# A change to a kernel

A Trainium2 kernel in raw Bass. Each change is traced through the code before it is run; then its result is given, and at the end why.

## The inputs

From the reference program:

~~~python
D_MODEL = 2048
BATCH = 1
SEQ = 256
DEPTH = 2
FFN_HIDDEN = ((8 * D_MODEL + 3 * 256 - 1) // (3 * 256)) * 256
SC_WIDTH = D_MODEL // 2
SC_KERNEL = 3
DN_HEADS = 8
DN_HEAD_DIM = 128
DN_WIDTH = DN_HEADS * DN_HEAD_DIM
DN_CONV = 4
DN_CHUNK = 64
HY_WIDTHS = [SC_WIDTH, SC_WIDTH, SC_WIDTH, 3 * DN_WIDTH, DN_WIDTH, DN_HEADS, DN_HEADS]
HY_COLS = sum(HY_WIDTHS)
NSA_HEADS = 16
NSA_KV_HEADS = 4
NSA_HEAD_DIM = 128
NSA_KV_WIDTH = NSA_KV_HEADS * NSA_HEAD_DIM
CMP_BLOCK = 32
CMP_STRIDE = 16
CMP_HIDDEN = 2 * NSA_HEAD_DIM
SEL_BLOCK = 64
N_SELECT = 16
WINDOW = 512
SEL_Q_BLOCK = 16
WIN_Q_BLOCK = 128
NSA_WIDTHS = [NSA_HEADS * NSA_HEAD_DIM] + [NSA_KV_WIDTH] * 6 + [3 * NSA_HEADS]
NSA_COLS = sum(NSA_WIDTHS)
ATTN_SCALE = NSA_HEAD_DIM ** -0.5
ROPE_THETA = 10000.0
LN_EPS = 1e-5
NORM_EPS = 1e-6
NEG_INF = -1e30
DEEPNORM_ALPHA = (2 * DEPTH) ** 0.25
DEEPNORM_BETA = (8 * DEPTH) ** -0.25
N_EVEN = (DEPTH + 1) // 2
N_ODD = DEPTH // 2
~~~

The reference program's inputs, by name, type and shape:

~~~text
x: float32 [1, 256, 2048]
positions: int32 [1, 256]
ln_mix_g: float32 [2, 2048]
ln_mix_b: float32 [2, 2048]
ln_ffn_g: float32 [2, 2048]
ln_ffn_b: float32 [2, 2048]
ffn_w_in: float32 [2, 2048, 11264]
ffn_w_out: float32 [2, 5632, 2048]
hy_w_in: float32 [1, 2048, 7184]
sc_conv_w: float32 [1, 3, 1024]
dn_conv_w: float32 [1, 4, 3072]
dn_a_log: float32 [1, 8]
dn_dt_bias: float32 [1, 8]
dn_norm_w: float32 [1, 128]
hy_w_out: float32 [1, 2048, 2048]
nsa_w_in: float32 [1, 2048, 5168]
cmp_pos_k: float32 [1, 32, 128]
cmp_w1_k: float32 [1, 4096, 256]
cmp_w2_k: float32 [1, 256, 128]
cmp_pos_v: float32 [1, 32, 128]
cmp_w1_v: float32 [1, 4096, 256]
cmp_w2_v: float32 [1, 256, 128]
nsa_w_out: float32 [1, 2048, 2048]
~~~

## The kernel

This version passes the check below. Parts that the changes do not touch are left out, as marked.

~~~python
from contextlib import ExitStack
import numpy as np
import concourse.bass as bass
from concourse import mybir
F32 = mybir.dt.float32
F32R = mybir.dt.float32r
I32 = mybir.dt.int32
ALU = mybir.AluOpType
ACT = mybir.ActivationFunctionType
AX = mybir.AxisListType
ds = bass.ds
P = 128
D = 2048
KT = D // P
SEQ = 256
NT = SEQ // P
DEPTH = 2
FFN = ((8 * D + 3 * 256 - 1) // (3 * 256)) * 256
FT = FFN // P
CH = 512
# ... lines 21 to 23 left out
NH, NG = 16, 4
HPG = NH // NG
DH = 128
CMPB, STRIDE = 32, 16
NCMP = SEQ // STRIDE - CMPB // STRIDE + 1
NCG = NCMP * NG
CMPH = 2 * DH
ALPHA = (2 * DEPTH) ** 0.25
# ... lines 32 to 39 left out
RAW_SLOTS, HL_SLOTS = 4, 4
# ... lines 41 to 44 left out
class Plan:
    def __init__(self):
        self.slab, self.chunk = {}, {}
        s = c = 0
# ... lines 49 to 55 stand in the diff
            s, c = s + slabs, c + chunks
def trunk(nc, x_in, positions, ln_mix_g, ln_mix_b, ln_ffn_g, ln_ffn_b, ffn_w_in, ffn_w_out,
# ... lines 58 to 61 left out
    S, C = plan.slab, plan.chunk
    ctx = ExitStack()
    with ctx:
        def sem(name):
            return ctx.enter_context(nc.semaphore(name))
# ... lines 67 to 74 left out
        w_hi = sb("w_hi", [P, HL_SLOTS, 1024], F32R)
        w_lo = sb("w_lo", [P, HL_SLOTS, 1024], F32R)
        xt_at = place[0]
        xt_hi = sb("xt_hi", [P, KT, SEQ], F32R)
        xt_lo = sb("xt_lo", [P, KT, SEQ], F32R)
        x = sb("x", [P, NT, D])
        a_hi = sb("a_hi", [P, 4, SEQ], F32R)
        a_lo = sb("a_lo", [P, 4, SEQ], F32R)
        big_at = place[0]
        big = sb("big", [P, 12288])
        yt = sb("yt", [P, KT, SEQ])
        gb_at = place[0]
        gb = sb("gb", [P, 2, D])
        ident = sb("ident", [P, P])
# ... lines 89 to 92 left out
        lnT = sb("lnT", [P, 2, KT])
        stats = sb("stats", [P, NT, 4, 6])
        mv = sb("mv", [P, NT, 2])
        rstd = sb("rstd", [P, NT])
        nmr = sb("nmr", [P, NT])
        eps_ln = sb("eps_ln", [P, 1])
# ... lines 99 to 102 left out
        used = 0
# ... lines 104 to 135 left out
        used = 0
        qT = part(NH * SEQ, "p (h t) -> p h t", h=NH)
        ksT = part(2 * NG * SEQ, "p (b h t) -> p b h t", b=2, h=NG)
        gates_out = ksT[:, 0, 0, :]
        vs = part(2 * NT * 512, "p (b t n) -> p b t n", b=2, t=NT)
        kcT = part(2 * NG * SEQ, "p (b h t) -> p b h t", b=2, h=NG)
        kcmpT = part(64)
        vcmp = part(NG * DH, "p (g d) -> p g d", g=NG)
# ... lines 144 to 166 left out
        gates = sm[:, 8:14, :].rearrange("p a b -> p (a b)").rearrange("p (t n) -> p t n", t=NT)
# ... lines 168 to 171 left out
        bank = [ctx.enter_context(nc.psum_tensor(f"bank{n}", [P, 512], F32)) for n in range(8)]
        def pair(c):
            return bank[2 * (c % 2)], bank[2 * (c % 2) + 1]
        slab_in = [sem(f"slab_in{n}") for n in range(RAW_SLOTS)]
        w_hi_ready, w_lo_ready = sem("w_hi_ready"), sem("w_lo_ready")
        half_used = sem("half_used")
        a_hi_ready, a_lo_ready = sem("a_hi_ready"), sem("a_lo_ready")
        pair_free = [sem(f"pair_free{n}") for n in range(2)]
        sp_ready = [sem(f"sp_ready{n}") for n in range(4)]
        sp_free = [sem(f"sp_free{n}") for n in range(4)]
        x_in_sem, small_in, nsa_in, w2_in = sem("x_in_sem"), sem("small_in"), sem("nsa_in"), sem("w2_in")
        gb_in, out_done = sem("gb_in"), sem("out_done")
        consts, pool_chain, x_scaled = sem("consts"), sem("pool_chain"), sem("x_scaled")
        dve, act_done = sem("dve"), sem("act_done")
        var_ready, std_ready, nmr_ready, x_normed = sem("var_ready"), sem("std_ready"), sem("nmr_ready"), sem("x_normed")
# ... lines 187 to 193 stand in the diff
        def pair(c):
            return bank[2 * (c % 2)], bank[2 * (c % 2) + 1]
        K, n_uses = {}, 0
        def uses(names):
            nonlocal n_uses
            for name in names:
                K[name] = n_uses
                n_uses += 1
# ... lines 202 to 213 left out
        for t in range(NT):
# ... lines 215 to 217 left out
            uses([("v", t, hh) for hh in range(2)])
# ... lines 219 to 227 stand in the diff
            uses([("q", 2 * g + a) for a in range(2)])
            for t in range(NT):
# ... lines 230 to 246 stand in the diff
        def hands(names):
# ... lines 248 to 259 left out
        def _(sp):
# ... lines 261 to 272 left out
            def chunk(s, w, col, i=None, per=0):
                for quad in range(4):
                    slab(s + quad, cols(w, quad, col), as_in, i, per)
            def outer(name, w, n):
                with sp.Fori(0, n // 4) as i:
                    for j in range(4):
                        slab(S[name] + j, w[ds(i * 512 + j * P, P), :], lambda v: v, i, 4)
            def ffn(name, layer):
                w = ffn_w_in[layer]
                for j in range(2):
                    chunk(S[name] + 4 * j, w, slice(j * FFN, j * FFN + CH))
                with sp.Fori(0, 5) as i:
                    for n in range(4):
                        chunk(S[name] + 8 + 4 * n, w, ds(i * 2 * CH + (n // 2 + 1) * CH + (n % 2) * FFN, CH), i, 16)
                outer("fout" + name[-1], ffn_w_out[layer], FT)
# ... lines 288 to 300 left out
            outer("out0", hy_w_out[0], KT)
# ... lines 302 to 307 stand in the diff
                        small("gates", w)
                for b, w1 in enumerate((cmp_w1_k, cmp_w1_v)):
# ... lines 310 to 326 stand in the diff
                return ap.rearrange("(a n) -> a n", a=1).to_broadcast([P, n])
            count = [0]
            def own(ins):
                count[0] += 1
                ins.then_inc(pool_chain, 1)
                pool.wait_ge(pool_chain, count[0])
# ... lines 333 to 355 left out
            def layer_norm(n, g, b):
                pool.wait_ge(gb_free, n + 1)
                if n:
                    pool.wait_ge(x_scaled, NT * n)
# ... lines 360 to 375 stand in the diff
                    for m, v, fill in ((neg_cmp, 0.0, NEG), (ok_cmp, 1.0, 0.0)):
# ... lines 377 to 384 left out
                for b, p in enumerate((cmp_pos_k, cmp_pos_v)):
                    pool.dma_start(posT[:, b, :], p).then_inc(nsa_in, 16)
            layer_norm(1, ln_ffn_g[0], ln_ffn_b[0])
            if stop != "l0":
                for b, w in enumerate((cmp_w2_k, cmp_w2_v)):
# ... lines 390 to 396 stand in the diff
            return raw[:, h // 2 % RAW_SLOTS, h % 2 * 1024:h % 2 * 1024 + 1024], h % HL_SLOTS
# ... lines 398 to 400 left out
        def _(act):
            h_next = [0]
            def halves(count, i=None, per=0):
                for _ in range(count):
                    h = h_next[0]
                    if h >= 2 * total_slabs:
                        return
                    src, slot = half_of(h)
                    if h % 2 == 0:
                        act.wait_ge(slab_in[h // 2 % RAW_SLOTS], at(16 * (h // 2 // RAW_SLOTS + 1), i, 2 * per))
                    if h >= HL_SLOTS:
                        act.wait_ge(half_used, at(h - HL_SLOTS + 1, i, per))
                    act.activation(w_hi[:, slot, :], src, ACT.Copy).then_inc(w_hi_ready, 1)
                    h_next[0] += 1
# ... lines 415 to 418 left out
            def chunk_in(c, i=None, per=0):
                act.wait_ge(half_used, at(chunk_end[c], i, 16 * per))
# ... lines 421 to 438 stand in the diff
                    act.wait_ge(half_used, at(2 * (S[name] + kt) - 6, i, 8))
                    col = kt if i is None else ds(i * 4 + kt, 1)
                    s_ = src[:, col, :]
                    act.activation(a_hi[:, kt % 4, :], s_, ACT.Copy).then_inc(a_hi_ready, 1)
                def quad(kt, i=None):
                    for j in range(4):
                        if kt + j + 1 < n:
                            split(kt + j + 1, i)
                        halves(2 if kt + j < n - 2 or i is not None else n - 1 - kt - j, i, 8)
# ... lines 448 to 469 stand in the diff
                def gate(c, n, i=None):
# ... lines 471 to 475 left out
                    ins.then_inc(pair_free[c % 2], 1)
                def put_hT(k, f, i=None):
                    for a in range(2):
                        act.wait_ge(sp_ready[(k + a) % 4], at((k + a) // 4 + 1, i, 1))
                        col = slice(f + 2 * a, f + 2 * a + 2) if i is None else ds(i * 8 + f + 2 * a, 2)
# ... lines 481 to 487 stand in the diff
                    for n in range(2):
# ... lines 489 to 595 left out
            for t in range(NT):
                for hh in range(2):
                    put(("v", t, hh), tiles_of(t, hh)[5])
                for hh in range(2):
                    n_ss += 1
                    act.wait_ge(for_act, n_ss)
                    done(act.activation(sm[:, 11, 4 * hh:4 * hh + 4], sm[:, 10, 4 * hh:4 * hh + 4], ACT.Sqrt,
                                        bias=eps_nm[:, :], scale=1.0 / DH))
                for hh in range(2):
                    put(("y", t, hh), yt[:, 8 + 4 * hh:12 + 4 * hh, t * P:(t + 1) * P])
            for hh in range(2):
# ... lines 607 to 615 stand in the diff
                act.wait_ge(for_act, 15)
                for r, n in ((slice(0, P), slice(0, 2)), (slice(0, NCG), slice(2, 3))):
                    m = 2 if n.start == 0 else 1
                    half_n = DH // 2
                    sv = sinb[r] if m == 2 else sinc[r].rearrange("p (t n) -> p t n", t=1)
# ... lines 621 to 627 stand in the diff
                    c = C["gates"]
                    act.activation(gates_out, chunk_in(c)[0][:, 0:SEQ], ACT.Copy).then_inc(pair_free[c % 2], 1)
                halves(8)
                if n:
                    wait_sp(act, ("gates",))
                    act.activation(gates, last_cols(("gates",), 3 * NH), ACT.Sigmoid).then_inc(sp_free[K[("gates",)] % 4], 1)
# ... lines 634 to 640 left out
            def put_hT(name):
                wait_sp(act, name)
                act.activation(cmp_hT[:, :, 0:NCG], sp_bank(name)[:, 0:128].rearrange("p (k n) -> p k n", k=2)[:, :, 0:NCG],
                               ACT.Copy).then_inc(sp_free[K[name] % 4], 1)
            for b in range(2):
# ... lines 646 to 653 left out
                act.activation(cmp_h[0:NCG], sums, ACT.Gelu_apprx_tanh).then_inc(pair_free[c % 2], 1)
            n_for = [15]
            def rope_stage(c):
                b = chunk_in(c)
                act.wait_ge(for_act, n_for[0])
                for t in range(NT):
# ... lines 660 to 686 stand in the diff
            def exps(g, t):
# ... lines 688 to 731 left out
            for t in range(NT):
# ... lines 733 to 741 stand in the diff
            n_own, n_pe, n_act = [0], [0], [0]
            def own(ins, i=None, per=0):
                n_own[0] += 1
                ins.then_inc(dve, 1)
                dv.wait_ge(dve, at(n_own[0], i, per))
# ... lines 747 to 750 left out
            def mark():
                marks[0] += 1
                return dv.memset(sm[:, 0, marks[0] % 16:marks[0] % 16 + 1], 0.0)
# ... lines 754 to 757 left out
            def halves(count, i=None, per=0):
                for _ in range(count):
                    h = h_next[0]
                    if h >= 2 * total_slabs:
                        return
                    src, slot = half_of(h)
                    dv.wait_ge(w_hi_ready, at(h + 1, i, per))
                    dv.tensor_tensor(w_lo[:, slot, :], src, w_hi[:, slot, :].bitcast(F32), ALU.subtract)\
                      .then_inc(w_lo_ready, 1)
                    h_next[0] += 1
# ... lines 768 to 774 left out
            def chunk_in(c, i=None, per=0):
                dv.wait_ge(half_used, at(chunk_end[c], i, 16 * per))
                return pair(c)
            def chunk_staged(c, i=None, per=0):
                dv.wait_ge(pair_free[c % 2], at(c // 2 + 1, i, per))
            def bc(ap, n):
                return ap.unsqueeze(1).to_broadcast([ap.shape[0], n, ap.shape[-1]])
# ... lines 782 to 813 stand in the diff
                    dv.wait_ge(a_hi_ready, at(A0[name] + kt + 1, i, 4))
                    col = kt if i is None else ds(i * 4 + kt, 1)
                    s_ = src[:, col, :]
                    dv.tensor_tensor(a_lo[:, kt % 4, :], s_, a_hi[:, kt % 4, :].bitcast(F32), ALU.subtract)\
                      .then_inc(a_lo_ready, 1)
                def quad(kt, i=None):
                    for j in range(4):
                        if kt + j + 1 < n:
                            split(kt + j + 1, i)
                        halves(2 if kt + j < n - 2 or i is not None else n - 1 - kt - j, i, 8)
# ... lines 824 to 869 stand in the diff
                def up(c, k, first, i=None):
                    chunk_staged(c - 1, i, 2)
                    b = chunk_in(c, i, 2)
                    if not first:
                        for a in range(2):
                            dv.wait_ge(sp_ready[(k - 2 + a) % 4], at((k - 2 + a) // 4 + 1, i, 1))
# ... lines 876 to 889 stand in the diff
# ... lines 890 to 992 left out
                to_pe(dv.tensor_tensor(T, bc(ident[:, :], 4), over(beta[:, heads_of(t, hh)], P), ALU.mult), ("rows", t, hh))
# ... lines 994 to 1004 left out
                sp_out(dv.tensor_tensor(AT, sp4(("kk", t, hh)), Dt, ALU.mult), ("kk", t, hh))
# ... lines 1006 to 1073 left out
                wait_sp(dv, ("y", 1, hh))
# ... lines 1075 to 1088 stand in the diff
                for a in range(n.start, n.stop):
# ... lines 1090 to 1146 left out
            def rope(c):
# ... lines 1148 to 1157 left out
                dv.tensor_tensor(rope_a, rope_a, rope_b, ALU.add).then_inc(for_pe, 1)
            def put_T(k, dst):
                for a in range(2):
                    dv.wait_ge(sp_ready[(k + a) % 4], (k + a) // 4 + 1)
                    dv.tensor_copy(dst(a), bank[4 + (k + a) % 4][:, :].rearrange("p (h t) -> p h t", h=2)).then_inc(sp_free[(k + a) % 4], 1)
            for b in range(2):
                halves(8)
                if b == 0:
# ... lines 1166 to 1174 stand in the diff
            def before(g, t):
# ... lines 1176 to 1224 left out
            for g in range(NG):
# ... lines 1226 to 1242 left out
                if n:
                    rope(C["q"] + g + 1)
# ... lines 1245 to 1254 stand in the diff
            def sp_use(name, i=None, per=0):
                k = K[name]
                if k >= 4:
                    pe.wait_ge(sp_free[k % 4], at(k // 4, i, per // 4))
                return bank[4 + k % 4]
            def sp_done(ins, name):
                ins.then_inc(sp_ready[K[name] % 4], 1)
            def handed(name):
                pe.wait_ge(for_pe, FP[name])
            def used(ins, h=None):
                ins.then_inc(half_used, 1)
            def passes(dst, l_hi, l_lo, r_hi, r_lo, start, stop, shared=False):
                pe.matmul(dst, l_hi, r_hi, start=start, stop=False, skip_group_check=shared)
# ... lines 1268 to 1279 stand in the diff
                        for t in range(NT):
                            ins = pe.transpose(b[:, a * SEQ + t * P:a * SEQ + (t + 1) * P],
                                               x[:, t, (2 * u + a) * P:(2 * u + a + 1) * P], ident[:, :])
# ... lines 1283 to 1289 stand in the diff
                    for kk in range(2):
                        kt = 4 * quad + 2 * hf + kk
                        cols = slice(kk * CH, (kk + 1) * CH)
# ... lines 1293 to 1305 left out
            def chunk(s, c, by_token, i=None, per=0, between=None, m=None, after=None):
                if c >= 2:
                    pe.wait_ge(pair_free[c % 2], at(c // 2, i, per // 2))
                b = pair(c)
                if between:
                    after = {2: between}
                for quad in range(4):
                    slab_in_chunk(s, quad, b, by_token, i, 4 * per, m, after)
# ... lines 1314 to 1332 left out
            def outer(name, n, layer):
# ... lines 1334 to 1356 left out
                with pe.Fori(0, n // 4 - 2) as i:
                    for kt in range(4, 8):
# ... lines 1359 to 1369 stand in the diff
                def hidden_T(pair_no, n_h, i=None):
                    pe.wait_ge(hid_ready, at(n_h, i, 2))
                    for a in range(2):
                        name = ("ffn", layer, 2 * pair_no + a)
                        b = sp_use(name, i, 4)
                        for f in range(2):
                            for t in range(NT):
# ... lines 1377 to 1384 stand in the diff
                        chunk(s0 + 12 + 8 * n, c0 + 3 + 2 * n, True, i, 4)
                hidden_T(10, n_hid + 11)
# ... lines 1387 to 1393 stand in the diff
            chunk(S["z1"], C["z1"], True, between=lambda: small_T("ba", C["ba"], ba_out))
# ... lines 1395 to 1457 left out
            for t in range(NT):
# ... lines 1459 to 1475 left out
                for hh in range(2):
# ... lines 1477 to 1488 stand in the diff
            def hidden_T(name, c):
                pe.wait_ge(pair_free[c % 2], c // 2 + 1)
# ... lines 1491 to 1550 left out
            def first():
                keys_cmp_T()
                hidden_T(("vh",), C["w1"] + 1)
            def second():
# ... lines 1555 to 1563 stand in the diff
                v = slice(t * P, (t + 1) * P)
# ... lines 1565 to 1615 left out
            for g in range(NG):
# ... lines 1617 to 1627 left out
                else:
                    for stage in stages.values():
# ... lines 1630 to 1636 stand in the diff
        'nsa_w_in', 'cmp_pos_k', 'cmp_w1_k', 'cmp_w2_k', 'cmp_pos_v', 'cmp_w1_v', 'cmp_w2_v', 'nsa_w_out']
# ... lines 1638 to 1665 left out
~~~

## The check

Each version is built for the chip and then run in the instruction-level simulator with its race detector on. The run must end, and the outputs must be finite and agree with the reference within bounds. A version can fail by a data race, a semaphore race, a deadlock, NaN or inf, wrong values, a read of memory that it has not written, or a refusal by the build. The simulator fills memory that was never written with NaN and refuses most reads of bytes that still belong to an earlier tile. The race detector takes semaphore waits and drains, with what follows from them, as order. Queue order serves between TensorE's matmuls and transposes, except in the row-tile case below; on another engine it does not order a compute instruction's write after an earlier compute instruction's read, whatever the distance. It also counts as data races, when nothing orders them, two engines on one PSUM bank and 32-partition quadrant, reads included; two matmuls from different row tiles of one tiling mode into one bank and quadrant; and two Pool instructions in which different Q7 cores both read or both write the same 16 partitions, the cores being counted from each operand's start partition. A wait on an engine's compute instruction covers its earlier compute instructions. Most reads of SBUF or PSUM bytes last written under another tensor's name are refused, padding included.

## Change 1, to the kernel above

~~~diff
--- before.py
+++ after.py
@@ -49,7 +49,7 @@
         for name, slabs, chunks in (
             ("z0", 4, 1), ("ba", 1, 1), ("z1", 4, 1), ("qkv", 24, 6), ("sc", 24, 6), ("out0", 16, 0),
             ("ffn0", 88, 22), ("fout0", FT, 0),
-            ("kc", 4, 1), ("gates", 1, 1), ("vc", 4, 1), ("w1", 8, 2), ("kv", 16, 4), ("q", 16, 4), ("out1", 16, 0),
+            ("vs", 4, 1), ("kc", 4, 1), ("gates", 1, 1), ("vc", 4, 1), ("w1", 8, 2), ("kv", 12, 3), ("q", 16, 4), ("out1", 16, 0),
             ("ffn1", 88, 22), ("fout1", FT, 0),
         ):
             self.slab[name], self.chunk[name] = s, c
@@ -187,7 +187,7 @@
         xt_hi_ready, xt_lo_ready = sem("xt_hi_ready"), sem("xt_lo_ready")
         stage_free, silu_done = sem("stage_free"), sem("silu_done")
         hid_ready = sem("hid_ready")
-        first_whole = sem("first_whole")
+        bank_whole, xT_ready, yt_by_act, yt_by_dve = sem("bank_whole"), sem("xT_ready"), sem("yt_by_act"), sem("yt_by_dve")
         ident_ready, out_ready = sem("ident_ready"), sem("out_ready")
         for_act, for_pe, from_act, gb_free = sem("for_act"), sem("for_pe"), sem("from_act"), sem("gb_free")
         block = ctx.enter_context(nc.Block())
@@ -219,9 +219,7 @@
             for hh in range(2):
                 uses([("o", t, hh)] + [("s", hh)] * (t == 0))
             uses([("y", t, hh) for hh in range(2)])
-        uses([("xT", 1, u) for u in range(8)])
         uses([("ffn", 0, n) for n in range(2 * FFN // CH)])
-        uses([("xT", 2, u) for u in range(8)])
         uses([("gates",), ("kh",), ("kcmp",), ("kcmpT",), ("vh",), ("vcmp",)])
         uses([("kv", b, a) for b in range(2) for a in range(2)])
         for g in range(NG):
@@ -230,17 +228,24 @@
                 uses([("c", g, t)] + [("s", g, t, b, k) for b in range(2) for k in range(t + 1)])
                 uses([("cT", g, t)] + [("pT", g, t, b, k) for b in range(2) for k in range(t + 1)])
                 uses([("co", g, t)] + [("po", g, t, b) for b in range(2)] + [("oT", g, t)])
-        uses([("xT", 3, u) for u in range(8)])
         uses([("ffn", 1, n) for n in range(2 * FFN // CH)])
         def sp_bank(name):
             return bank[4 + K[name] % 4]
         def wait_sp(eng, name, i=None, per=0):
             eng.wait_ge(sp_ready[K[name] % 4], at(K[name] // 4 + 1, i, per // 4))
+        HEAD = ("ffn0", "vs", "ffn1")
+        def turned_bank(n, t, q):
+            c = C[HEAD[n]]
+            return bank[4 + q] if t else pair(c + 1)[q % 2]
+        def feature(t, q):
+            return slice(4 * q, 4 * q + 4), slice(t * P, (t + 1) * P)
+        def turn_no(n, t, q):
+            return 8 * n + 4 * t + q + 1
         def wait_sp_read(eng, name):
             eng.wait_ge(sp_free[K[name] % 4], K[name] // 4 + 1)
         chunk_end = {}
-        for name, m in (("ba", 0), ("z0", 1), ("z1", 1), ("qkv", 6), ("sc", 6), ("ffn0", 22), ("gates", 0), ("kc", 1), ("vc", 1), ("w1", 2),
-                        ("kv", 4), ("q", 4), ("ffn1", 22)):
+        for name, m in (("ba", 0), ("z0", 1), ("z1", 1), ("qkv", 6), ("sc", 6), ("ffn0", 22), ("vs", 1), ("gates", 0), ("kc", 1), ("vc", 1), ("w1", 2),
+                        ("kv", 3), ("q", 4), ("ffn1", 22)):
             for n in range(m or 1):
                 chunk_end[C[name] + n] = 2 * S[name] + (8 * (n + 1) if m else 2)
         FP, n_fp = {}, 0
@@ -302,6 +307,7 @@
             ffn("ffn0", 0)
             if stop != "l0":
                 w = nsa_w_in[0]
+                chunk(S["vs"], w, slice(3072 + CH, 3072 + 2 * CH))
                 for b, name in enumerate(("kc", "vc")):
                     chunk(S[name], w, slice(2048 + b * CH, 2048 + (b + 1) * CH))
                     if b == 0:
@@ -310,17 +316,17 @@
                     for q in range(4):
                         slab(S["w1"] + 4 * b + q, w1[0][q * 1024:(q + 1) * 1024, :].rearrange("(l p) n -> p l n", p=P),
                              lambda v: v.rearrange("p (l n) -> p l n", l=8))
-                for n in range(4):
-                    chunk(S["kv"] + 4 * n, w, slice(3072 + n * CH, 3072 + (n + 1) * CH))
+                for n, col in enumerate((0, 2, 3)):
+                    chunk(S["kv"] + 4 * n, w, slice(3072 + col * CH, 3072 + (col + 1) * CH))
                 for j in range(4):
                     chunk(S["q"] + 4 * j, w, slice(j * CH, (j + 1) * CH))
                 outer("out1", nsa_w_out[0], KT)
                 ffn("ffn1", 1)
-            for n in range(2 * NT):
+            pieces = [(0, slice(0, D // 2)), (0, slice(D // 2, D))] + [(1, slice(c * CH, (c + 1) * CH)) for c in range(4)]
+            for n, (t, col) in enumerate(pieces):
                 sp.wait_ge(out_ready, n + 1)
-                rows, col = slice(n // 2 * P, (n // 2 + 1) * P), slice(n % 2 * D // 2, (n % 2 + 1) * D // 2)
-                sp.dma_start(out[0, rows, col], x[:, n // 2, col]).then_inc(out_done, 16)
-            sp.wait_ge(out_done, 16 * 2 * NT)
+                sp.dma_start(out[0, t * P:(t + 1) * P, col], x[:, t, col]).then_inc(out_done, 16)
+            sp.wait_ge(out_done, 16 * len(pieces))
         @block.gpsimd
         def _(pool):
             def bcast(ap, n):
@@ -360,16 +366,6 @@
                 for a, v in enumerate((g, b)):
                     pool.dma_start(gb[:, a, :], bcast(v, D)).then_inc(gb_in, 16)
                 pool.dma_start(lnT[:, :, :], ln_by_feature[:, n, :, :]).then_inc(gb_in, 16)
-                pool.wait_ge(gb_in, 48 * (n + 1))
-                last = 2 * DEPTH - 1 if stop != "l0" else 1
-                if n < last:
-                    for bk in range(4):
-                        wait_sp(pool, ("xT", n + 1, 4 + bk))
-                else:
-                    return
-                for t in range(NT):
-                    own(pool.tensor_tensor(x[:, t, :], x[:, t, :], gb[:, 0, :], ALU.mult))
-                    pool.tensor_tensor(x[:, t, :], x[:, t, :], gb[:, 1, :], ALU.add).then_inc(x_scaled, 1)
             layer_norm(0, ln_mix_g[0], ln_mix_b[0])
             if stop != "l0":
                 for t in range(NT):
@@ -390,7 +386,7 @@
                     pool.dma_start(w2[:, b, :, :], w[0].rearrange("(k p) n -> p k n", p=P)).then_inc(w2_in, 16)
                 layer_norm(2, ln_mix_g[1], ln_mix_b[1])
                 layer_norm(3, ln_ffn_g[1], ln_ffn_b[1])
-        total_slabs = S["kc"] if stop == "l0" else S["fout1"] + FT
+        total_slabs = S["vs"] if stop == "l0" else S["fout1"] + FT
         LEAD = 3
         A0 = {"out0": 0, "fout0": KT, "out1": KT + FT, "fout1": 2 * KT + FT}
         def half_of(h):
@@ -421,18 +417,11 @@
                 return pair(c)
             def split_xt(m):
                 for q in range(4):
-                    if m == 0:
-                        for u in (2 * q, 2 * q + 1):
-                            wait_sp(act, ("xT", m, u))
-                            ins = act.activation(xt_hi[:, 2 * u:2 * u + 2, :], sp_bank(("xT", m, u))[:, :].rearrange("p (a t) -> p a t", a=2),
-                                                 ACT.Copy)
-                        ins.then_inc(xt_hi_ready, 1)
-                        continue
                     for u in (2 * q, 2 * q + 1):
-                        wait_sp_read(act, ("xT", m, u))
-                    act.activation(xt_hi[:, 4 * q:4 * q + 4, :], yt[:, 4 * q:4 * q + 4, :], ACT.Copy).then_inc(xt_hi_ready, 1)
-                    if q < LEAD - 1:
-                        halves(1)
+                        wait_sp(act, ("xT", m, u))
+                        ins = act.activation(xt_hi[:, 2 * u:2 * u + 2, :], sp_bank(("xT", m, u))[:, :].rearrange("p (a t) -> p a t", a=2),
+                                             ACT.Copy)
+                    ins.then_inc(xt_hi_ready, 1)
             def outer(name, n):
                 src = outer_src(name)
                 def split(kt, i=None):
@@ -448,22 +437,44 @@
                 split(0)
                 loop_over(n // 4 - 1, 8, lambda i: quad(0, i))
                 quad(n - 4)
-            def ln(n, last=False):
-                def normalise(t):
-                    act.wait_ge(nmr_ready, NT * n + t + 1)
-                    m = 4 if t else 1
-                    for c in range(m):
-                        if c == 2:
-                            halves(1)
-                        v = x[:, t, c * D // m:(c + 1) * D // m]
-                        act.activation(v, v, ACT.Identity, bias=nmr[:, t:t + 1], scale=rstd[:, t:t + 1]).then_inc(x_normed, 1)
-                for t in range(NT):
-                    act.wait_ge(var_ready, NT * n + t + 1)
-                    act.activation(rstd[:, t:t + 1], mv[:, t, 1:2], ACT.Sqrt, bias=eps_ln[:, :]).then_inc(std_ready, 1)
-                    if t == 0 and not last:
-                        normalise(0)
-                if not last:
-                    normalise(1)
+            n_yt = [0]
+            def root(n, t):
+                act.wait_ge(var_ready, NT * n + t + 1)
+                act.activation(rstd[:, t:t + 1], mv[:, t, 1:2], ACT.Sqrt, bias=eps_ln[:, :]).then_inc(std_ready, 1)
+            def normalise(n, t):
+                act.wait_ge(nmr_ready, NT * n + t + 1)
+                for c in range(2):
+                    v = x[:, t, c * D // 2:(c + 1) * D // 2]
+                    act.activation(v, v, ACT.Identity, bias=nmr[:, t:t + 1], scale=rstd[:, t:t + 1]).then_inc(x_normed, 1)
+            def turned_hi(n, t, q):
+                kts, tok = feature(t, q)
+                if q % 2:
+                    act.wait_ge(xT_ready, turn_no(n, t, q))
+                    src = turned_bank(n, t, q)
+                    for a in range(4):
+                        kt = 4 * q + a
+                        ins = act.activation(yt[:, kt, tok], src[:, a * P:(a + 1) * P], ACT.Identity,
+                                             bias=lnT[:, 1, kt:kt + 1], scale=lnT[:, 0, kt:kt + 1])
+                    n_yt[0] += 1
+                    ins.then_inc(yt_by_act, 1)
+                    act.wait_ge(yt_by_act, n_yt[0])
+                else:
+                    act.wait_ge(yt_by_dve, 4 * n + 2 * t + q // 2 + 1)
+                act.activation(xt_hi[:, kts, tok], yt[:, kts, tok], ACT.Copy).then_inc(xt_hi_ready, 1)
+            def ln(n):
+                root(n, 0)
+                normalise(n, 0)
+                act.wait_ge(gb_in, 48 * (n + 1))
+                halves(2)
+                turned_hi(n, 0, 0)
+                turned_hi(n, 0, 1)
+                root(n, 1)
+                halves(2)
+                turned_hi(n, 0, 2)
+                normalise(n, 1)
+                turned_hi(n, 0, 3)
+                for q in range(4):
+                    turned_hi(n, 1, q)
             def ffn(layer):
                 c0, k0 = C[f"ffn{layer}"], K[("ffn", layer, 0)]
                 n_sg = layer * (FFN // CH)
@@ -481,7 +492,7 @@
                         dst = hT[:, col, :]
                         act.activation(dst, bank[4 + (k + a) % 4][:, :].rearrange("p (a t) -> p a t", a=2),
                                        ACT.Copy).then_inc(sp_free[(k + a) % 4], 1)
-                halves(8)
+                halves(7)
                 gate(c0, 0)
                 halves(8)
                 def body(i):
@@ -607,9 +618,8 @@
                 wait_sp_read(act, ("y", 1, hh))
             outer("out0", KT)
             ln(0)
-            split_xt(1)
             ffn(0)
-            ln(1, stop == "l0")
+            ln(1)
             if stop == "l0":
                 return
             def rotary_tables():
@@ -621,7 +631,13 @@
                     cv = cosb[r] if m == 2 else cosc[r].rearrange("p (t n) -> p t n", t=1)
                     act.activation(sv[:, :, half_n:], angle[r, n, :], ACT.Sin)
                     done(act.activation(cv[:, :, half_n:], turns[r, n, :], ACT.Sin, bias=half_pi[r], scale=-1.0))
-            split_xt(2)
+            def keep_values(n, c):
+                b = chunk_in(c)
+                for t in range(NT):
+                    ins = act.activation(vs[:, n, t, :], b[t][:, :], ACT.Copy)
+                ins.then_inc(pair_free[c % 2], 1)
+            halves(7)
+            keep_values(0, C["vs"])
             for n, kv in enumerate(("kc", "vc")):
                 if n:
                     halves(2)
@@ -660,27 +676,19 @@
                     ins = act.activation(rope_in[:, t, :], b[t][:, :], ACT.Copy)
                 ins.then_inc(pair_free[c % 2], 1)
                 n_for[0] += 1
-            for n in range(4):
-                if n == 0:
-                    halves(3)
-                    wait_sp(act, ("kcmp",))
-                    put_hT(("vh",))
-                    halves(5)
-                else:
-                    halves(8)
-                if n == 1:
-                    name = ("vcmp",)
-                    wait_sp(act, name)
-                    act.activation(vcmp[0:NCMP], sp_bank(name)[0:NCMP, :].rearrange("p (g d) -> p g d", g=NG), ACT.Copy)\
-                       .then_inc(sp_free[K[name] % 4], 1)
-                c = C["kv"] + n
-                if n % 2 == 0:
-                    rope_stage(c)
-                    continue
-                b = chunk_in(c)
-                for t in range(NT):
-                    ins = act.activation(vs[:, n // 2, t, :], b[t][:, :], ACT.Copy)
-                ins.then_inc(pair_free[c % 2], 1)
+            halves(3)
+            wait_sp(act, ("kcmp",))
+            put_hT(("vh",))
+            halves(5)
+            rope_stage(C["kv"])
+            halves(8)
+            name = ("vcmp",)
+            wait_sp(act, name)
+            act.activation(vcmp[0:NCMP], sp_bank(name)[0:NCMP, :].rearrange("p (g d) -> p g d", g=NG), ACT.Copy)\
+               .then_inc(sp_free[K[name] % 4], 1)
+            rope_stage(C["kv"] + 1)
+            halves(8)
+            keep_values(1, C["kv"] + 2)
             def from_dve():
                 n_for[0] += 1
                 act.wait_ge(for_act, n_for[0])
@@ -733,9 +741,9 @@
                 wait_sp_read(act, ("oT", NG - 1, t))
             outer("out1", KT)
             ln(2)
-            split_xt(3)
             ffn(1)
-            ln(3, True)
+            for t in range(NT):
+                root(3, t)
         @block.vector
         def _(dv):
             h_next = [0]
@@ -782,32 +790,13 @@
             def over(ap, n):
                 return ap.unsqueeze(2).to_broadcast([ap.shape[0], ap.shape[1], n])
             def split_xt(m):
-                if m:
-                    dv.wait_ge(gb_in, 48 * m)
                 for q in range(4):
-                    if m == 0:
-                        dv.wait_ge(xt_hi_ready, q + 1)
-                        for u in (2 * q, 2 * q + 1):
-                            v = slice(2 * u, 2 * u + 2)
-                            dv.tensor_tensor(xt_lo[:, v, :], sp_bank(("xT", m, u))[:, :].rearrange("p (a t) -> p a t", a=2),
-                                             xt_hi[:, v, :].bitcast(F32), ALU.subtract).then_inc(sp_free[K[("xT", m, u)] % 4], 1)
-                        mark().then_inc(xt_lo_ready, 1)
-                        continue
+                    dv.wait_ge(xt_hi_ready, q + 1)
                     for u in (2 * q, 2 * q + 1):
-                        name = ("xT", m, u)
-                        wait_sp(dv, name)
-                        for a in range(2):
-                            kt = 2 * u + a
-                            src = sp_bank(name)[:, a * SEQ:(a + 1) * SEQ]
-                            ins = dv.tensor_scalar(yt[:, kt, :], src, lnT[:, 0, kt:kt + 1], lnT[:, 1, kt:kt + 1],
-                                                   ALU.mult, ALU.add)
-                        ins.then_inc(sp_free[K[name] % 4], 1)
-                    if q < LEAD:
-                        halves(1)
-                    dv.wait_ge(xt_hi_ready, 4 * m + q + 1)
-                    v = slice(4 * q, 4 * q + 4)
-                    dv.tensor_tensor(xt_lo[:, v, :], yt[:, v, :], xt_hi[:, v, :].bitcast(F32), ALU.subtract)\
-                      .then_inc(xt_lo_ready, 1)
+                        v = slice(2 * u, 2 * u + 2)
+                        dv.tensor_tensor(xt_lo[:, v, :], sp_bank(("xT", m, u))[:, :].rearrange("p (a t) -> p a t", a=2),
+                                         xt_hi[:, v, :].bitcast(F32), ALU.subtract).then_inc(sp_free[K[("xT", m, u)] % 4], 1)
+                    mark().then_inc(xt_lo_ready, 1)
             def outer(name, n):
                 src = outer_src(name)
                 def split(kt, i=None):
@@ -824,46 +813,88 @@
                 split(0)
                 loop_over(n // 4 - 1, 8, lambda i: quad(0, i))
                 quad(n - 4)
-            def ln(n, last=False):
-                name = ("out0", "fout0", "out1", "fout1")[n]
+            def moments(n, t, c):
+                if 4 * t + c < 7:
+                    dv.wait_ge(bank_whole, 7 * n + 4 * t + c + 1)
+                else:
+                    dv.wait_ge(half_used, 2 * (S[("out0", "fout0", "out1", "fout1")[n]] + (FT if n % 2 else KT)))
+                v = x[:, t, c * CH:(c + 1) * CH]
+                own(dv.scalar_tensor_tensor(v, v, ALPHA, bank[4 * t + c][:, :], ALU.mult, ALU.add))
+                ins = dv.bn_stats(stats[:, t, c, :], v)
+                if c == 3:
+                    own(ins)
+                    dv.bn_aggr(mv[:, t, :], stats[:, t, :, :].rearrange("p c s -> p (c s)")).then_inc(var_ready, 1)
+            def inverse(n, t):
+                dv.wait_ge(std_ready, NT * n + t + 1)
+                own(dv.reciprocal(rstd[:, t:t + 1], rstd[:, t:t + 1]))
+            def scale(n, t):
+                inverse(n, t)
+                dv.scalar_tensor_tensor(nmr[:, t:t + 1], mv[:, t, 0:1], -1.0, rstd[:, t:t + 1], ALU.mult, ALU.mult)\
+                  .then_inc(nmr_ready, 1)
+            def turned_y(n, t, q):
+                tok = feature(t, q)[1]
+                dv.wait_ge(xT_ready, turn_no(n, t, q))
+                src = turned_bank(n, t, q)
+                for a in range(4):
+                    kt = 4 * q + a
+                    ins = dv.tensor_scalar(yt[:, kt, tok], src[:, a * P:(a + 1) * P], lnT[:, 0, kt:kt + 1], lnT[:, 1, kt:kt + 1],
+                                           ALU.mult, ALU.add)
+                ins.then_inc(yt_by_dve, 1)
+            def turned_lo(n, t, q):
+                kts, tok = feature(t, q)
+                dv.wait_ge(xt_hi_ready, 4 + turn_no(n, t, q))
+                dv.tensor_tensor(xt_lo[:, kts, tok], yt[:, kts, tok], xt_hi[:, kts, tok].bitcast(F32), ALU.subtract)\
+                  .then_inc(xt_lo_ready, 1)
+            def first_moments(n):
                 if n:
                     dv.wait_ge(x_scaled, NT * n)
                 else:
                     dv.wait_ge(x_in_sem, 16 * NT)
-                def add(t):
-                    for c in range(4):
-                        v = x[:, t, c * CH:(c + 1) * CH]
-                        ins = dv.scalar_tensor_tensor(v, v, ALPHA, bank[4 * t + c][:, :], ALU.mult, ALU.add)
-                    own(ins)
-                def moments(t):
-                    for c in range(4):
-                        ins = dv.bn_stats(stats[:, t, c, :], x[:, t, c * CH:(c + 1) * CH])
-                    own(ins)
-                    dv.bn_aggr(mv[:, t, :], stats[:, t, :, :].rearrange("p c s -> p (c s)")).then_inc(var_ready, 1)
-                def scale(t):
-                    dv.wait_ge(std_ready, NT * n + t + 1)
-                    own(dv.reciprocal(rstd[:, t:t + 1], rstd[:, t:t + 1]))
-                    if not last:
-                        dv.scalar_tensor_tensor(nmr[:, t:t + 1], mv[:, t, 0:1], -1.0, rstd[:, t:t + 1], ALU.mult, ALU.mult)\
-                          .then_inc(nmr_ready, 1)
-                def result(t):
-                    for c in range(2):
-                        v, w = x[:, t, c * D // 2:(c + 1) * D // 2], slice(c * D // 2, (c + 1) * D // 2)
-                        own(dv.scalar_tensor_tensor(v, v, mv[:, t, 0:1], gb[:, 0, w], ALU.subtract, ALU.mult))
-                        dv.scalar_tensor_tensor(v, v, rstd[:, t:t + 1], gb[:, 1, w], ALU.mult, ALU.add).then_inc(out_ready, 1)
-                dv.wait_ge(first_whole, n + 1)
-                add(0)
-                moments(0)
-                dv.wait_ge(half_used, 2 * (S[name] + (FT if n % 2 else KT)))
-                add(1)
-                scale(0)
-                moments(1)
-                if last:
-                    dv.wait_ge(gb_in, 48 * (n + 1))
-                    result(0)
-                scale(1)
-                if last:
-                    result(1)
+                for c in range(4):
+                    moments(n, 0, c)
+                moments(n, 1, 0)
+            def ln(n):
+                first_moments(n)
+                scale(n, 0)
+                for c in range(1, 4):
+                    moments(n, 1, c)
+                dv.wait_ge(gb_in, 48 * (n + 1))
+                turned_y(n, 0, 0)
+                halves(1)
+                turned_lo(n, 0, 0)
+                halves(1)
+                turned_lo(n, 0, 1)
+                scale(n, 1)
+                turned_y(n, 0, 2)
+                halves(2)
+                turned_lo(n, 0, 2)
+                turned_lo(n, 0, 3)
+                turned_y(n, 1, 0)
+                turned_y(n, 1, 2)
+                for q in range(4):
+                    turned_lo(n, 1, q)
+            def residual(n, j):
+                t, c = j // 2, j % 2
+                v, w = x[:, t, c * D // 2:(c + 1) * D // 2], slice(c * D // 2, (c + 1) * D // 2)
+                own(dv.tensor_tensor(v, v, gb[:, 0, w], ALU.mult))
+                ins = dv.tensor_tensor(v, v, gb[:, 1, w], ALU.add)
+                if c:
+                    ins.then_inc(x_scaled, 1)
+            def result(t, cols):
+                v = x[:, t, cols]
+                own(dv.scalar_tensor_tensor(v, v, mv[:, t, 0:1], gb[:, 0, cols], ALU.subtract, ALU.mult))
+                dv.scalar_tensor_tensor(v, v, rstd[:, t:t + 1], gb[:, 1, cols], ALU.mult, ALU.add).then_inc(out_ready, 1)
+            def last_ln(n):
+                first_moments(n)
+                dv.wait_ge(gb_in, 48 * (n + 1))
+                inverse(n, 0)
+                result(0, slice(0, D // 2))
+                for c in range(1, 4):
+                    moments(n, 1, c)
+                result(0, slice(D // 2, D))
+                inverse(n, 1)
+                for c in range(4):
+                    result(1, slice(c * CH, (c + 1) * CH))
             def ffn(layer):
                 c0, k0 = C[f"ffn{layer}"], K[("ffn", layer, 0)]
                 n_hid = layer * (FFN // CH)
@@ -876,14 +907,16 @@
                     for t in range(NT):
                         ins = dv.tensor_tensor(hid[:, t, :], b[t][:, :], sg[:, t, :], ALU.mult)
                         ins.then_inc(hid_ready if t else pair_free[c % 2], 1)
-                halves(16)
+                halves(3)
+                for j in range(4):
+                    halves(3)
+                    residual(2 * layer, j)
                 up(c0 + 1, k0, True)
                 def body(i):
                     for n in range(2):
                         halves(16, i, 32)
                         up(c0 + 3 + 2 * n, k0 + 2 + 2 * n, False, i)
                 loop_over(5, 32, body)
-                outer(f"fout{layer}", FT)
             dv.memset(sm[:, 15, :], 0.0).then_inc(stage_free, 2)
             halves(LEAD)
             split_xt(0)
@@ -1075,14 +1108,17 @@
             mark().then_inc(gb_free, 1)
             outer("out0", KT)
             ln(0)
-            split_xt(1)
+            ffn(0)
             mark().then_inc(gb_free, 1)
-            ffn(0)
-            ln(1, stop == "l0")
+            outer("fout0", FT)
+            ln(1)
             if stop == "l0":
                 return
-            split_xt(2)
-            halves(3)
+            halves(1)
+            for j in range(4):
+                halves(2)
+                residual(1, j)
+            halves(1)
             dv.wait_ge(nsa_in, 16 * 6)
             rows = [(slice(0, P), slice(0, 2)), (slice(0, NCG), slice(2, 3))]
             for r, n in rows:
@@ -1166,9 +1202,11 @@
                     name = ("kcmpT",)
                     wait_sp(dv, name)
                     sp_out(dv.tensor_copy(kcmpT[:, 0:NCG], sp_bank(name)[:, 0:NCG]), name)
-                rope(C["kv"] + 2 * b)
-                halves(8)
-                put_T(K[("kv", b, 0)], lambda a: ksT[:, b, 2 * a:2 * a + 2, :])
+                else:
+                    put_T(K[("kv", 0, 0)], lambda a: ksT[:, 0, 2 * a:2 * a + 2, :])
+                rope(C["kv"] + b)
+            halves(8)
+            put_T(K[("kv", 1, 0)], lambda a: ksT[:, 1, 2 * a:2 * a + 2, :])
             wait_sp_read(dv, ("gates",))
             nmax, sums, cf = sm[:, 4, :], sm[:, 5, :], sm[:, 6, :]
             gate_v = gates.rearrange("p t (h b) -> p t h b", b=3)
@@ -1245,10 +1283,10 @@
             mark().then_inc(gb_free, 1)
             outer("out1", KT)
             ln(2)
-            split_xt(3)
+            ffn(1)
             mark().then_inc(gb_free, 1)
-            ffn(1)
-            ln(3, True)
+            outer("fout1", FT)
+            last_ln(3)
         @block.tensor
         def _(pe):
             n_pe = [0]
@@ -1268,12 +1306,9 @@
                 pe.matmul(dst, l_hi, r_lo, start=False, stop=False, skip_group_check=shared)
                 return pe.matmul(dst, l_lo, r_hi, start=False, stop=stop, skip_group_check=shared)
             def xT(m):
-                if m == 0:
-                    pe.wait_ge(ident_ready, 1)
-                    pe.wait_ge(x_in_sem, 16 * NT)
+                pe.wait_ge(ident_ready, 1)
+                pe.wait_ge(x_in_sem, 16 * NT)
                 for u in range(8):
-                    if m and u % 2 == 0:
-                        pe.wait_ge(x_normed, 5 * (m - 1) + 2 + u // 2)
                     name = ("xT", m, u)
                     b = sp_use(name)
                     for a in range(2):
@@ -1283,7 +1318,7 @@
                     sp_done(ins, name)
             def slab_in_chunk(s, quad, b, by_token, i, per, m, after):
                 if m is not None:
-                    pe.wait_ge(xt_lo_ready, 4 * m + quad + 1)
+                    pe.wait_ge(xt_lo_ready, quad + 1)
                 for hf in range(2):
                     h = 2 * (s + quad) + hf
                     pe.wait_ge(w_lo_ready, at(h + 1, i, 2 * per))
@@ -1359,11 +1394,58 @@
                         tile(kt, range(NT), i)
                 for kt in range(n - 4, n - 2):
                     tile(kt, range(NT))
+                h0 = 2 * (S[name] + n - 2)
+                pe.wait_ge(w_lo_ready, h0 + 4)
                 for t in range(NT):
-                    for kt in range(n - 2, n):
-                        ins = tile(kt, range(t, t + 1))
-                        if t == 0 and kt == n - 1:
-                            ins.then_inc(first_whole, 1)
+                    v = slice(t * P, (t + 1) * P)
+                    for c in range(4):
+                        hf, cols = c // 2, slice(c % 2 * CH, (c % 2 + 1) * CH)
+                        for k in range(2):
+                            kt, slot = n - 2 + k, (h0 + 2 * k + hf) % HL_SLOTS
+                            pe.wait_ge(a_lo_ready, A0[name] + kt + 1)
+                            ins = passes(bank[4 * t + c][:, :], a_hi[:, kt % 4, v], a_lo[:, kt % 4, v],
+                                         w_hi[:, slot, cols], w_lo[:, slot, cols], False, k == 1)
+                            if t and c == 1 and k == 0:
+                                ins.then_inc(half_used, 1)
+                            if t and c == 3:
+                                ins.then_inc(half_used, 1 if k else 2)
+                        if 4 * t + c < 7:
+                            ins.then_inc(bank_whole, 1)
+            def x_tile_T(n, t, q):
+                pe.wait_ge(x_normed, 4 * n + 2 * t + q // 2 + 1)
+                b = turned_bank(n, t, q)
+                for a in range(4):
+                    ins = pe.transpose(b[:, a * P:(a + 1) * P], x[:, t, (4 * q + a) * P:(4 * q + a + 1) * P], ident[:, :])
+                ins.then_inc(xT_ready, 1)
+            def head(n):
+                s, b = S[HEAD[n]], pair(C[HEAD[n]])
+                def tokens_of(t, quad):
+                    pe.wait_ge(xt_lo_ready, 4 + turn_no(n, t, quad))
+                    for hf in range(2):
+                        h = 2 * (s + quad) + hf
+                        pe.wait_ge(w_lo_ready, h + 1)
+                        for kk in range(2):
+                            kt, v = 4 * quad + 2 * hf + kk, slice(t * P, (t + 1) * P)
+                            cols = slice(kk * CH, (kk + 1) * CH)
+                            ins = passes(b[t][:, :], xt_hi[:, kt, v], xt_lo[:, kt, v], w_hi[:, h % HL_SLOTS, cols],
+                                         w_lo[:, h % HL_SLOTS, cols], kt == 0, kt == KT - 1)
+                        if t:
+                            used(ins)
+                x_tile_T(n, 0, 0)
+                x_tile_T(n, 0, 1)
+                tokens_of(0, 0)
+                x_tile_T(n, 0, 2)
+                tokens_of(0, 1)
+                x_tile_T(n, 0, 3)
+                x_tile_T(n, 1, 0)
+                x_tile_T(n, 1, 1)
+                tokens_of(1, 0)
+                x_tile_T(n, 1, 2)
+                tokens_of(1, 1)
+                x_tile_T(n, 1, 3)
+                pe.wait_ge(xt_lo_ready, 4 + turn_no(n, 1, 3))
+                for quad in (2, 3):
+                    slab_in_chunk(s, quad, b, True, None, 0, None, None)
             def ffn(layer):
                 s0, c0 = S[f"ffn{layer}"], C[f"ffn{layer}"]
                 n_hid = layer * (FFN // CH)
@@ -1377,8 +1459,8 @@
                                 ins = pe.transpose(b[:, f * SEQ + t * P:f * SEQ + (t + 1) * P],
                                                    hid[:, t, (2 * a + f) * P:(2 * a + f + 1) * P], ident[:, :])
                         sp_done(ins, name)
-                for n in range(2):
-                    chunk(s0 + 4 * n, c0 + n, True, m=None if n else 2 * layer + 1)
+                head(2 * layer)
+                chunk(s0 + 4, c0 + 1, True)
                 with pe.Fori(0, 5) as i:
                     for n in range(2):
                         chunk(s0 + 8 + 8 * n, c0 + 2 + 2 * n, True, i, 4, lambda: hidden_T(n, n_hid + n + 1, i))
@@ -1387,7 +1469,7 @@
                 outer(f"fout{layer}", FT, layer)
             order = {"out0": ("y", 1, 1), "fout0": ("ffn", 0, 21), "out1": ("oT", NG - 1, NT - 1), "fout1": ("ffn", 1, 21)}
             ks_before = {n: range(K[last] + 1) for n, last in order.items()}
-            chunks_before = {"out0": C["ffn0"], "fout0": C["kc"], "out1": C["ffn1"], "fout1": C["fout1"]}
+            chunks_before = {"out0": C["ffn0"], "fout0": C["vs"], "out1": C["ffn1"], "fout1": C["fout1"]}
             xT(0)
             chunk(S["z0"], C["z0"], True, m=0)
             small(S["ba"], C["ba"])
@@ -1477,12 +1559,11 @@
                     handed(("on", t, hh))
                     transposes(("y", t, hh), [tiles[hh][1][:, h, :] for h in range(4)])
             outer("out0", KT, 0)
-            xT(1)
             ffn(0)
             if stop == "l0":
                 return
-            xT(2)
-            chunk(S["kc"], C["kc"], False, m=2)
+            head(1)
+            chunk(S["kc"], C["kc"], False)
             small(S["gates"], C["gates"])
             chunk(S["vc"], C["vc"], False, between=lambda: small_T("gates", C["gates"], gates_out))
             n_fpe = n_fp
@@ -1555,9 +1636,9 @@
                 if b_ == 0:
                     values_cmp()
                 turned([("kv", b_, a) for a in range(2)])
+            chunk(S["kv"], C["kv"], True, between=first)
             for b_ in range(2):
-                chunk(S["kv"] + 8 * b_, C["kv"] + 2 * b_, True, between=None if b_ else first)
-                chunk(S["kv"] + 8 * b_ + 4, C["kv"] + 2 * b_ + 1, True, between=second)
+                chunk(S["kv"] + 4 * b_ + 4, C["kv"] + b_ + 1, True, between=second)
             chunk(S["q"], C["q"], True)
             n_fa = 16
             def scores(g, t):
@@ -1630,7 +1711,6 @@
                         stage()
             heads_out(NG - 1, 1)
             outer("out1", KT, 1)
-            xT(3)
             ffn(1)
 _INS = ['x', 'positions', 'ln_mix_g', 'ln_mix_b', 'ln_ffn_g', 'ln_ffn_b', 'ffn_w_in', 'ffn_w_out',
         'hy_w_in', 'sc_conv_w', 'dn_conv_w', 'dn_a_log', 'dn_dt_bias', 'dn_norm_w', 'hy_w_out',
~~~

### Trace

1. The diff, in order.
- Plan: "vs" (4 slabs, 1 chunk) goes in before "kc"; "kv" falls to 12 slabs and 3 chunks.
- Semaphores: `first_whole` goes; `bank_whole`, `xT_ready`, `yt_by_act`, `yt_by_dve` arrive.
- Uses: the xT groups 1, 2 and 3 (8 each) leave `K`; `HEAD`, `turned_bank`, `feature`, `turn_no` and new `chunk_end` entries arrive.
- SP: the vs chunk loads first, kv columns become 0, 2, 3, and the output goes out in six pieces.
- Pool: `layer_norm` loses its x scaling and its waits.
- ACT: `ln` becomes `root`, `normalise`, `turned_hi`; `halves(7)` stands before the first gate; `keep_values` and the kv sequence are rewritten.
- DVE: `moments`, `scale`, `turned_y`, `turned_lo`, `residual`, `last_ln`; `outer("fout…")` moves out of `ffn`; kv order changes.
- PE: the outer tail runs per bank; `x_tile_T` and `head` arrive; xT(1..3) go.

2. Plan numbering. C: z0 0, ba 1, z1 2, qkv 3, sc 9, ffn0 15, vs 37, kc 38, gates 39, vc 40, w1 41, kv 43, q 46, ffn1 50. ffn1 was 50 before (kc 37, kv 42 to 45), so it does not move. kc at 38 waits `pair_free[0]` at 19, and the even chunks 0 to 36 number 19. Gates at 39 wait `pair_free[1]` at 19, the odd chunks 1 to 37, the last freed by `keep_values`. Removing 8 uses at a time leaves `K % 4` alone.

3. Outer tail: do the half counts add up? Four halves remain, h0 to h0+3. At t=1 the increments are 1 (c=1, k=0), 2 (c=3, k=0) and 1 (c=3, k=1), which is 4. At c=1, k=0 the half h0 has had its last use; at c=3, k=0 so have h0+1 and h0+2. `bank_whole` gets 7 per norm, matching `7 * n + 4 * t + c + 1`, and bank 7 is covered by `half_used`.

4. Halves on ACT and DVE. `outer` ends at exactly the next slab's first half. ACT in ffn: 2+2 in `ln`, 7, then 8, giving 19 = 16 + LEAD. DVE: 1+1+2 in `ln`, then 3 + 4·3 = 15, giving 19. The two agree. For vs, ACT takes 4+7 = 11 = 8+3, and DVE takes 4+1+8+1 = 14, the former 6 plus 8.

5. PSUM in head(0). c = 15, so `pair(15)` is banks 2, 3 and `pair(16)` is banks 0, 1. The t=0 transposes go to banks 0, 1, 0, 1, and those of t=1 to banks 4 to 7. Could q=2 overwrite bank 0 before DVE has read it? `tokens_of(0, 0)` stands before it and waits `xt_lo_ready` 5, which `turned_lo(0, 0)` gives after `turned_y(0, 0)`; bank 0 is read by then. For q=3 on bank 1, `tokens_of(0, 1)` waits 6, which follows ACT's read through `xt_hi_ready`. Both are ordered.

6. Does the three-engine handshake of `ln`/`head` advance? n = 0 by hand. `split_xt(0)` leaves `xt_lo_ready` = 4 (one `mark().then_inc(xt_lo_ready, 1)` per q), and `xt_hi_ready` = 4.
- ACT normalises t=0 and issues `halves(2)`. PE runs `x_tile_T(0,0)` and `x_tile_T(0,1)`: `xT_ready` = 2.
- DVE `turned_y(0,0)` needs 1 and passes. ACT `turned_hi(0,0)`: xt_hi 5. DVE `turned_lo(0,0)`: xt_lo 5.
- ACT `turned_hi(0,1)` needs xT 2: xt_hi 6. DVE `turned_lo(0,1)`: xt_lo 6. ACT `root(n, 1)` lets DVE `scale(n, 1)` pass.
- PE `tokens_of(0,0)` needs xt_lo 5 and the first two low halves, which DVE has issued. Then `x_tile_T(0,2)`: xT 3.
- DVE `turned_y(0,2)` needs 3 and passes; `halves(2)` follows, fed by ACT's second `halves(2)`. ACT `turned_hi(0,2)`: xt_hi 7. DVE `turned_lo(0,2)`: xt_lo 7.
- PE `tokens_of(0,1)` needs xt_lo 6, then `x_tile_T(0,3)`: xT 4. ACT `normalise(n, 1)` has its `nmr_ready`; `turned_hi(0,3)`: xt_hi 8. DVE `turned_lo(0,3)`: xt_lo 8.

7. The t=1 half. PE runs `x_tile_T(n, 1, 0)` and `x_tile_T(n, 1, 1)`: xT 6. Next on PE is `tokens_of(1, 0)`, which opens with `pe.wait_ge(xt_lo_ready, 4 + turn_no(n, t, quad))`: turn_no(0,1,0) = 0 + 4 + 0 + 1 = 5, so it wants 9. `xt_lo_ready` stands at 8.

Who gives the ninth? DVE `turned_lo(n, 1, 0)`. DVE's order is `turned_lo(n, 0, 3)`, `turned_y(n, 1, 0)`, `turned_y(n, 1, 2)`, then `for q in range(4): turned_lo(n, 1, q)`. `turned_y(n, 1, 0)` wants xT 5 and passes. `turned_y(n, 1, 2)` waits `xT_ready` at turn_no(0,1,2) = 7. The seventh increment is that of PE's `x_tile_T(n, 1, 2)`, which the code places after `tokens_of(1, 0)`.

So PE waits for xt_lo 9 from DVE, and DVE waits for xT 7 from PE.

8. Can anything else break the cycle? `xT_ready` is incremented only in `x_tile_T`, by 1 per call: (0,0), (0,1), (0,2), (0,3), (1,0), (1,1) give 6. `xt_lo_ready` is incremented only by `split_xt(0)` and `turned_lo`: 4 + 4 = 8. ACT gets through `turned_hi(1,0)` and `turned_hi(1,1)`, then stops at `turned_hi(1,2)` on `yt_by_dve` 4, which `turned_y(1,2)` would give. It touches neither of the two counters. Each engine executes its own waits in its program's order, so neither side can step past. The Trainium skill's hang page lists "an unsatisfiable set of dependencies / semaphore waits" first among kernel-level causes.

9. Remaining places, briefly. `residual` writes x after DVE has waited on every `xt_hi_ready` of that norm, so all transposes have read it; `x_scaled` gets 2 per norm. Pool now issues the w2 load at `gb_free` 2, without the former wait for the second xT's transposes. Where `w2` lies is in left-out lines, so that stays open; it would in any case come after ffn0's body, later than step 7. The kv columns (0, 2, 3) match `rope(C["kv"] + b)` and `keep_values(1, C["kv"] + 2)`.

10. Weighing. The cycle of step 7 lies in the first norm, is independent of timing, and stops PE, DVE and ACT before ffn0's first chunk is complete. The earlier accesses on this path are ordered. The open w2 question lies behind a point that the run does not reach. The forecast is a deadlock in `ln(0)`/`head(0)`.

Verdict before the run: it deadlocks (chance of passing: 3 in 100).

### Result

The version deadlocked.

~~~text
DeadlockException: Deadlock detected!
simulate(): machine quiescent with 23 timeline(s) still parked — deadlock:
  core 0 I-1605: parked on SemWait { wait: SyncWait { sync_type: semaphore, id: 142, ant_name: Some("yt_by_dve"), wait_mode: sem_ge_imm, wait_value: Some(4), wait_reg: None }, receive_overhead_ns: 8 }
  core 0 I-286: parked on SemWait { wait: SyncWait { sync_type: semaphore, id: 105, ant_name: Some("w_lo_ready"), wait_mode: sem_ge_imm, wait_value: Some(152), wait_reg: None }, receive_overhead_ns: 0 }
  core 0 I-4365: parked on SemWait { wait: SyncWait { sync_type: semaphore, id: 140, ant_name: Some("xT_ready"), wait_mode: sem_ge_imm, wait_value: Some(7), wait_reg: None }, receive_overhead_ns: 7 }
[cut]
~~~

## Trying a fix

Step 7 found this fault. `xT_ready` 7 is DVE's wait in `turned_y(0, 1, 2)`, and `yt_by_dve` 4 is ACT's in `turned_hi(0, 1, 2)`. `w_lo_ready` 152 is likely SP's slab wait; PE's own wait is likely in the cut part. Transposing that tile before `tokens_of(1, 0)` suffices.

~~~diff
--- before.py
+++ after.py
@@ -1440,6 +1440,6 @@
                 x_tile_T(n, 1, 0)
                 x_tile_T(n, 1, 1)
+                x_tile_T(n, 1, 2)
                 tokens_of(1, 0)
-                x_tile_T(n, 1, 2)
                 tokens_of(1, 1)
                 x_tile_T(n, 1, 3)
~~~

PE now raises `xT_ready` to 7 before it waits for `xt_lo_ready` 9, in all three heads. DVE passes `turned_y(n, 1, 2)` and gives 9, 10 and 11, PE transposes the last tile, and 12 follows. Bank 6 is free, since its moments precede `x_normed`. No count changes. The main risk is a race that the deadlock hid: Pool's tables and the w2 load now start earlier, and their places are left out. Chance of passing: 66 in 100.

The patched version failed with a data race.

~~~text
RaceCondition: Single-core race (core 0)
WRITE(big_57) without proper synchronization with prior op WRITE(big_57) which is Activation instruction #519, but this WRITE is only synchronized with Activation instructions through #517. The current op is SDMA packets on SWDGE queue 0 (qPoolDynamic) engines 0,1,2,3,4,5,6,7,8,9,10,11,12,13,14,15 (#17 on engine 0).
Prior Instruction I-1880 : ACT Activation wait:S[sp_ready3]>=38 out=[dt.float32@big_57_set+10752:[[12288, 128], [1, 512]]] in=[dt.float32@bank7_set:[[512, 128], [1, 512]], 0, 1, 0] func=ActivationFunctionType.Copy  update:S[sp_free3]++1
[cut]
~~~

### A second try, on top of the first

The first fault is gone and another that it hid now shows. The message puts ACT instruction #519, a write of `big_57` from element 10752, before an SDMA write ordered only up to #517. 10752 is 42 · 256, so the ACT write is `put_hT`'s last two of 44 feature tiles. The SDMA write is likely the w2 load, which step 9 left open. After change 1, `layer_norm(1, …)` holds Pool only for `gb_free` 2, marked before `outer("fout0", FT)`, and for `x_scaled` 2. The removed `wait_sp(pool, ("xT", n + 1, 4 + bk))` had kept the load behind the second norm's transposes. A repair can supply that order without delaying the `gb` load, which those transposes need. A wait between the two for `xT_ready` 16 does so.

~~~diff
--- before.py
+++ after.py
@@ -383,4 +383,5 @@
             layer_norm(1, ln_ffn_g[0], ln_ffn_b[0])
             if stop != "l0":
+                pool.wait_ge(xT_ready, turn_no(1, 1, 3))
                 for b, w in enumerate((cmp_w2_k, cmp_w2_v)):
                     pool.dma_start(w2[:, b, :, :], w[0].rearrange("(k p) n -> p k n", p=P)).then_inc(w2_in, 16)
~~~

The sixteenth transpose group follows `fout0`'s matmuls, and these follow both engines' last reads of `hT`, hence ACT #519 too. Only PE raises `xT_ready`, so the count is safe. No cycle arises: `head(1)` needs the `gb` load, already issued, and not w2. The remaining risk lies in the attention layer, not yet reached: scratch behind left-out lines may share bytes with the earlier `vs` write or with the reordered kv stages. Chance of passing: 70 in 100.

The patched version passed the check.

The patched version passed (it was not run on a chip), so both faults are cured under the check. The lines that place `w2` and `hT` are left out; that the two share bytes is inferred from the message, which names an ACT write and an SDMA write into `big`, and from the pass once the w2 load waits. The swap gives up the `tokens_of(1, 0)` matmuls between the second and third t = 1 transposes; moving `turned_y(n, 1, 2)` behind `turned_lo(n, 1, 0)` would also open the cycle, untested. The Pool wait lasts somewhat past the last `hT` read.

## Why change 1 failed

The first rule follows from the code: the increment that a wait needs must not stand, in its own engine's program, behind a wait for something that the waiting engine gives only later. In the earlier passing kernel `xT(1)` issued all its transposes before the first chunk. A chip would hang too: the Trainium skill's hang page lists unsatisfiable semaphore waits as a cause.

The second rule follows from the check's notion of order: a load into bytes that another engine's compute instructions used needs a wait that covers their last write and reads. `gb_free` 2 and `x_scaled` 2 come before `outer("fout0", FT)`, so they free `gb` but not `hT`.

The trace in hindsight. Steps 6 and 7 decided the first run, by walking `xT_ready` to 6 and `xt_lo_ready` to 8 and then finding the waits for 7 and 9. Step 8 foretold the `yt_by_dve` wait at 4. The counts in steps 2 to 4 recount correctly: 19 even chunks, 19 halves on both engines, 1 + 2 + 1 half uses. Step 1 says too much of Pool: `layer_norm` loses its waits for `gb_in` and for the transposes, but keeps those for `gb_free` and, where `n` is not 0, `x_scaled`. Step 9 left the w2 load open and placed it behind the deadlock; the run of the first try then stopped on an SDMA write into `big`, and the patched version, which delays that load, passed.

To carry over. When a change interleaves transposes with matmuls that need their converted results, write each engine's waits and increments in program order, and check that no engine waits for a later transpose before giving what the earlier matmuls need. When it removes a wait or moves a mark, look for every later load that the old wait also held back.
